# A change to a kernel

A Trainium2 kernel in raw Bass. Each change is traced through the code before it is run; then its result is given, and at the end why.

## The inputs

From the reference program:

~~~python
D_MODEL = 1024
BATCH = 1
SEQ = 256
DEPTH = 2
DEC_BATCH = 1
DEC_SEQ = 256
PAST_LEN = 128
GRID_W = 64
Q_BLOCK = 128
ROPE_THETA = 10000.0
EPS = 1e-6
N_HEADS_A = 8
N_KV_HEADS_A = 2
HEAD_DIM_A = 64
N_HEADS_B = 8
QK_NOPE_DIM = 64
QK_ROPE_DIM = 32
V_DIM_B = 64
Q_LORA = 256
KV_LORA = 128
WIDTH_A = N_HEADS_A * HEAD_DIM_A
WIDTH_B = N_HEADS_B * V_DIM_B
D_MIX = WIDTH_A + WIDTH_B
KV_WIDTH_A = N_KV_HEADS_A * HEAD_DIM_A
D_IN = WIDTH_A + 2 * KV_WIDTH_A + Q_LORA + KV_LORA + QK_ROPE_DIM
D_FF = 2816
CONV_W = 3
N_MOD = 6
kernel_name = "hybrid_gqa_mla_convffn_encoder"
_drawn_inputs = setup_inputs
def setup_inputs(seed: int = 0) -> dict:
    key = jax.random.key(seed)
    ks = jax.random.split(key, 24)
    f32 = jnp.float32
    def nrm(k, shape, scale):
        return jax.random.normal(k, shape, f32) * scale
    def gain(k, shape):
        return 1.0 + 0.02 * jax.random.normal(k, shape, f32)
    return {
        "x_prompt": nrm(ks[0], (BATCH, SEQ, D_MODEL), 1.0),
        "x_sample": nrm(ks[1], (DEC_BATCH, DEC_SEQ, D_MODEL), 1.0),
        "c_prompt": nrm(ks[2], (BATCH, D_MODEL), 1.0),
        "c_sample": nrm(ks[3], (DEC_BATCH, D_MODEL), 1.0),
        "w_ada": nrm(ks[4], (DEPTH, D_MODEL, N_MOD * D_MODEL), 0.02),
        "b_ada": nrm(ks[5], (DEPTH, N_MOD * D_MODEL), 0.01),
        "g_attn": gain(ks[6], (DEPTH, D_MODEL)),
        "w_in": nrm(ks[7], (DEPTH, D_MODEL, D_IN), D_MODEL ** -0.5),
        "g_q_a": gain(ks[8], (DEPTH, HEAD_DIM_A)),
        "g_k_a": gain(ks[9], (DEPTH, HEAD_DIM_A)),
        "g_cq": gain(ks[10], (DEPTH, Q_LORA)),
        "w_uq": nrm(ks[11], (DEPTH, Q_LORA, N_HEADS_B * (QK_NOPE_DIM + QK_ROPE_DIM)), Q_LORA ** -0.5),
        "g_ckv": gain(ks[12], (DEPTH, KV_LORA)),
        "w_ukv": nrm(ks[13], (DEPTH, KV_LORA, N_HEADS_B * (QK_NOPE_DIM + V_DIM_B)), KV_LORA ** -0.5),
        "g_out_a": gain(ks[14], (DEPTH, WIDTH_A)),
        "g_out_b": gain(ks[15], (DEPTH, WIDTH_B)),
        "w_o": nrm(ks[16], (DEPTH, D_MIX, D_MODEL), D_MIX ** -0.5),
        "g_ffn": gain(ks[17], (DEPTH, D_MODEL)),
        "w_up": nrm(ks[18], (DEPTH, D_MODEL, 2 * D_FF), D_MODEL ** -0.5),
        "conv_w": nrm(ks[19], (DEPTH, CONV_W, 2 * D_FF), CONV_W ** -0.5),
        "conv_b": nrm(ks[20], (DEPTH, 2 * D_FF), 0.01),
        "w_down": nrm(ks[21], (DEPTH, D_FF, D_MODEL), D_FF ** -0.5),
        "g_final": gain(ks[22], (D_MODEL,)),
    }
def setup_inputs(seed=0):
    import zlib
    import numpy as np
    out = dict(_drawn_inputs(seed))
    spreads = {}
    factors = {'g_attn': 8.0,
     'g_q_a': 8.0,
     'g_k_a': 8.0,
     'g_cq': 8.0,
     'g_ckv': 6.842,
     'g_out_a': 7.082,
     'g_out_b': 7.209,
     'g_ffn': 5.532,
     'conv_b': 8.0,
     'g_final': 2.821}
    for name, (base, spread) in spreads.items():
        noise = np.random.default_rng([zlib.crc32(name.encode()), seed]).standard_normal(out[name].shape)
        drawn = base * np.exp(spread * noise) if base else spread * noise
        out[name] = __import__('jax').numpy.asarray(drawn.astype(out[name].dtype))
    for name, factor in factors.items():
        out[name] = (out[name] * factor).astype(out[name].dtype)
    return out
~~~

## The kernel

This version passes the check below. Parts that the changes do not touch are left out, as marked.

~~~python
from contextlib import ExitStack
import concourse.bass as bass
import numpy as np
from concourse import mybir
F32 = mybir.dt.float32
F32R = mybir.dt.float32r
ALU = mybir.AluOpType
ACT = mybir.ActivationFunctionType
AX_X = mybir.AxisListType.X
P = 128
D_MODEL = 1024
DEPTH = 2
SEQ = 256
NSEQ = 2
T = NSEQ * SEQ
TT = T // P
KD = D_MODEL // P
# ... lines 18 to 29 left out
FT = D_FF // P
N_MOD = 6
# ... lines 32 to 38 left out
CHUNKS = [(C_Q, HEADS * HD, 2), (C_CQ, Q_LORA + KV_LORA + ROT, 2), (C_K, 2 * KV_HEADS * HD, 4)]
# ... lines 40 to 44 left out
S_IN = 0
S_UQ = S_IN + 10
S_UKV = S_UQ + 2
# ... lines 48 to 55 left out
SLOTS = _at
# ... lines 57 to 60 left out
PC_GCQ = PC_GOUT + KD
PC_GCKV = PC_GCQ + 2
PC_BADA = PC_GCKV + 1
PC_CW = PC_BADA + N_MOD * KD
PC_CB = PC_CW + 3 * 2 * FT
NPC = PC_CB + 2 * FT
SHIFT_A, SCALE_A, GATE_A, SHIFT_F, SCALE_F, GATE_F = range(N_MOD)
PAIRS = [("a", s, (p, p + 4)) for s in range(NSEQ) for p in range(4)]
PAIRS += [("b", s, (h, h + 1)) for s in range(NSEQ) for h in range(0, HEADS, 2)]
NP = len(PAIRS)
NA = NP // 2
def pair_tile(j):
    group, _, heads = PAIRS[j]
    return heads[0] if group == "a" else KD // 2 + heads[0] // 2
N_EVENTS = 3 * KD // 2
SUM_BANK = (6, 6, 4)
GROUP_TILES = (range(TT), range(TT // 2), range(TT // 2, TT))
GROUP_AT = (0, TT, TT)
S_BANK, PT_BANK, QT_BANK, O_BANK = (0, 2), 4, 6, 7
QK_BLOCKS = [(0, 0, 8), (1, 8, 2)]
ORDER = [(0, SCALE_A), (0, SCALE_F), (0, GATE_A), (0, SHIFT_F), (0, GATE_F),
         (1, SHIFT_A), (1, SCALE_A), (1, GATE_A), (1, SCALE_F), (1, SHIFT_F), (1, GATE_F)]
READY = [(0, SCALE_A), (0, GATE_A), (0, SHIFT_F), (0, SCALE_F)] + ORDER[4:]
ADA_NUMBER = {v: n for n, v in enumerate(READY)}
ADA_RING = 4
STREAMED = (2, 3)
N_PE = KD * len(STREAMED)
STREAM_ENDS = [4 * a + 3 for a in range(len(STREAMED))]
DVE_SLOTS = [(n, j) for n in range(len(ORDER)) if n not in STREAMED for j in range(KD)]
K_PE = KD + KD // 2
def stream(n, j):
    if n in STREAMED:
        return K_PE + KD * STREAMED.index(n) + j
# ... lines 94 to 100 stand in the diff
N_UPD = TAIL + 2 * (KD - TAIL)
def ada_plan():
# ... lines 103 to 114 stand in the diff
ADA_TAKES = {key: n for key, _, n in ADA_PLAN}
ADA_SLOT_AT = [0] * KD + [at for _, at, n in ADA_PLAN for _ in range(n)]
N_ADA = KD * len(ORDER)
assert len(ADA_SLOT_AT) == N_ADA, len(ADA_SLOT_AT)
AHEAD = 2 * RING
def behind(k):
    at = ADA_SLOT_AT[k - ADA_RING]
    if k < KD + ADA_RING:
        return RING + k - KD
    attention = at - at % SLOTS + S_WO - 1
# ... lines 125 to 127 left out
assert ADA_BEHIND[-1] < DEPTH * SLOTS
def plan_banks(L, count):
# ... lines 130 to 149 left out
    for m in range(TAIL):
        take(("wo", m), m)
    for i in range(N_UPD - TAIL):
        take(("wo_half", i), HALF_BANKS[i % 3])
# ... lines 154 to 166 left out
def encoder_kernel(nc, x_t, x_rows, c_t, c_rows, w_slots, shift_slots, ada_slots, params, g_qk, g_fin, tables, q_table, ident_d, y_t):
    ctx = ExitStack()
    with ctx:
        base = [16512]
        def sem(name):
            return ctx.enter_context(nc.semaphore(name))
# ... lines 173 to 194 left out
        o_t = put("o_t", [P, KD, T])
# ... lines 196 to 206 left out
        eps = put("eps", [P, 1])
# ... lines 208 to 212 left out
        st_o = put("st_o", [P, 2, 8])
        nmx = put("nmx", [P, NP, 4])
        rsum = put("rsum", [P, NP, 4])
        rinv = put("rinv", [P, NP, 4])
# ... lines 217 to 260 left out
        ps = ctx.enter_context(nc.psum_tensor("ps", [P, 8, 512], F32))
# ... lines 262 to 333 left out
        qt_full = sem("qt_full")
        s_full = sem("s_full")
        pt_full = sem("pt_full")
        o_full = sem("o_full")
        o_done = sem("o_done")
        pt_ready = sem("pt_ready")
        rows_scaled = sem("rows_scaled")
        o_summed = sem("o_summed")
# ... lines 342 to 351 stand in the diff
        mid_tap = sem("mid_tap")
        taps_done = sem("taps_done")
        sil_ready = sem("sil_ready")
        af_ready = sem("af_ready")
        a_hi_ready = sem("a_hi_ready")
        a_ready = sem("a_ready")
        y_done = sem("y_done")
        stored = sem("stored")
# ... lines 360 to 363 left out
        def wait_full(eng, L, key, plus=0):
            eng.wait_ge(full[bank(key)], n_use(L, key) + 1 + plus)
        def wait_free(eng, L, key, plus=0):
# ... lines 367 to 369 left out
        def event(e):
            if e < KD // 2:
                return e, slice(0, T), ga_hi[:, e, :], ga_lo[:, e, :]
            s, p = divmod(e - KD // 2, KD // 2)
            c = slice(s * SEQ, (s + 1) * SEQ)
            return KD // 2 + p, c, h_hi[:, p, c], h_lo[:, p, c]
        def sum_view(n):
            return ps[:, SUM_BANK[n], 0:T if n == 0 else SEQ]
# ... lines 378 to 382 left out
        def _(sp):
# ... lines 384 to 439 left out
            for n in range(RING, DEPTH * SLOTS):
# ... lines 441 to 445 left out
            for s, k0, k1 in stores:
                c = slice(s * SEQ, (s + 1) * SEQ)
# ... lines 448 to 451 left out
        def _(pool):
            nc.gpsimd.memset(ones[:], 1.0)
            nc.gpsimd.memset(eps[:], EPS)
# ... lines 455 to 458 left out
            def lo_quarter(j, n, q):
                if q == 0:
                    pool.wait_ge(hi_done, n + 1)
                c = slice(q * SLOT // 4, (q + 1) * SLOT // 4)
                nc.gpsimd.tensor_tensor(w_lo[:, j, c], w_raw[:, j, c], w_hi[:, j, c].bitcast(F32), ALU.subtract)
# ... lines 464 to 493 left out
            for L in range(DEPTH):
# ... lines 495 to 498 left out
                lo_slots(L * SLOTS + (RING if L == 0 else 0), L * SLOTS + S_WO + 1)
                if L + 1 < DEPTH:
                    head_tables(L + 1)
                def add_squares(j):
                    group, s, _ = PAIRS[j]
                    k, c = pair_tile(j), slice(s * SEQ, (s + 1) * SEQ)
                    total = (ssum if group == "a" else ssq_b)[:, c]
                    pool.wait_ge(o_done, NP * L + j + 1)
                    if k % 4 == 0:
                        nc.gpsimd.tensor_tensor(total, o_t[:, k, c], o_t[:, k, c], ALU.mult)
                    else:
                        nc.gpsimd.tensor_tensor(o_sq[:, 0, :], o_t[:, k, c], o_t[:, k, c], ALU.mult)
                        nc.gpsimd.drain()
# ... lines 512 to 523 stand in the diff
            mm = nc.tensor.matmul
            pe.sem_inc(slot_free, RING - 1)
            def slot(L, s):
                pe.wait_ge(split_done, L * SLOTS + s + 1)
                return (L * SLOTS + s) % RING
            def product(out, stat, mov, first, last, release=0):
                hh = mm(out, stat[0], mov[0], start=first, stop=False)
                hl = mm(out, stat[0], mov[1], start=False, stop=False)
# ... lines 532 to 559 left out
                for t in range(TT):
                    last = nc.tensor.transpose(ps[:, LAT_BANK[i], t * P:t * P + P], proj[:, t, i * P:i * P + P], ident[:])
                last.then_inc(full[LAT_BANK[i]], 1)
            def out_operand(k, c):
                return [r[:, k, c] for r in (ga_hi, ga_lo)] if k < KD // 2 else [r[:, k - KD // 2, c] for r in (h_hi, h_lo)]
            def out_part(L, m, ks, release=0):
                j = slot(L, S_WO + m)
                if 0 in ks:
# ... lines 568 to 575 stand in the diff
                    last.then_inc(full[bank(("wo", m))], 1)
            def half_out(L, m, s, release):
                key = ("wo_half", m - TAIL + s * (KD - TAIL))
                c = slice(s * SEQ, (s + 1) * SEQ)
                j = slot(L, S_WO + m)
                wait_free(pe, L, key)
                for k in range(KD):
                    last = product(ps[:, bank(key), c], [r[:, j, k * P:k * P + P] for r in (w_hi, w_lo)],
                                   out_operand(k, c), k == 0, k == KD - 1, release * int(k == 0))
                last.then_inc(full[bank(key)], 1)
            def half_down(L, m, s, release):
                g = len(GROUPS) - 1
                key = ("down_half", m - TAIL + s * (KD - TAIL))
                c = slice(s * SEQ, (s + 1) * SEQ)
# ... lines 590 to 608 left out
            def keep_warm(n, b):
                for _ in range(n):
                    mm(ps[:, b, P:2 * P], ones[:], ones[:], start=True, stop=True)
            def keep_warm_by_columns(b):
                two = ones[:].rearrange("p (o c) -> p o c", o=1).broadcast_to([P, 2, P])
                four = ones[:].rearrange("p (o c) -> p o c", o=1).broadcast_to([P, 4, P])
                for _ in range(4):
                    for u in range(2):
                        mm(ps[64 * u:64 * u + 64, b, 0:2 * P], ones[:, 0:64], two, start=True, stop=True)
                for _ in range(2):
# ... lines 619 to 639 left out
            for L in range(DEPTH):
# ... lines 641 to 647 left out
                def part(c, j, k, t, out, first, last, release=0):
                    _, width, n = CHUNKS[c]
# ... lines 650 to 691 left out
                for t in range(TT):
                    if t % 2 == 0:
                        wait_free(pe, L, ("kv", t // 2))
                    for k in range(KD):
                        if t == 0 and k % 4 == 0:
                            slot(L, S_IN + S_CHUNK[2] + k // 4)
                        j = (L * SLOTS + S_IN + S_CHUNK[2] + k // 4) % RING
# ... lines 699 to 719 left out
                for n in range(HEADS):
                    j = slot(L, S_UQ + n // 4)
# ... lines 722 to 741 left out
                def expand_keys(p):
                    j = (L * SLOTS + S_UKV) % RING
# ... lines 744 to 748 left out
                def fill(j):
                    _, s, heads = PAIRS[j]
                    pe.wait_ge(qt_ready, NA * L + j)
# ... lines 752 to 760 left out
                def scores(j):
                    group, s, heads = PAIRS[j]
                    c = slice(s * SEQ, (s + 1) * SEQ)
                    if group == "a":
                        pe.wait_ge(qt_ready, NA * L + j + 1)
# ... lines 766 to 771 left out
                    else:
                        pe.wait_ge(exp_ready, 4 * (NP * L + j - 1))
                    if j == NA:
                        pe.wait_ge(krt_ready, L + 1)
                    for q in range(2):
                        if group == "a":
                            parts = [(q_t[:, j % 2, q * P:q * P + P], ka_t[:, c])]
                        else:
                            p, at = heads[0] // 2, s * SEQ + q * P
                            parts = [(qn[:, p, at:at + P], kn[:, p, c]), (qr[:, p, at:at + P], kr_t[:, c])]
                        for n, (st, mv) in enumerate(parts):
                            for u in range(2):
                                r = slice(64 * u, 64 * u + 64)
                                last = mm(ps[:, S_BANK[j % 2] + u, q * SEQ:(q + 1) * SEQ], st[r], mv[r], start=n == 0,
                                          stop=n == len(parts) - 1)
                    last.then_inc(s_full, 1)
                def prob_transposes(j):
# ... lines 789 to 791 left out
                    pe.wait_ge(pt_ready, NP * L + j)
                    pe.wait_ge(rows_scaled, NP * L + j + 1)
# ... lines 794 to 801 left out
                def outputs(j):
                    group, s, heads = PAIRS[j]
                    if j == 0:
                        pe.wait_ge(va_ready, 2 * L + 2)
                        pe.wait_ge(free[O_BANK], n_use(L, ("key", 3)) + 1)
                    pe.wait_ge(o_done, NP * L + j)
                    if L == 0 and j < 4 * len(STREAMED):
                        stream_select(j)
                    pe.wait_ge(pt_ready, NP * L + j + 1)
                    for k in range(2):
                        for u in range(2):
                            v = va[:, 2 * s + k, u, :] if group == "a" else vb[:, 2 * s + k, heads[u], :]
                            last = mm(ps[64 * u:64 * u + 64, O_BANK, 0:SEQ], v, prob_t[:, j % 2, u, k, :],
                                      start=(k == 0), stop=(k == 1))
                    last.then_inc(o_full, 1)
                def group_sums(n):
                    pe.wait_ge(o_summed, (NP - 1) * L + (NA, NA + 4, NP - 1)[n])
                    if n == 0:
                        pe.wait_ge(qt_ready, NA * (L + 1))
                        pe.wait_ge(part_taken, 4 * len(STREAMED))
                    elif n == 1:
                        pe.wait_ge(on_ready, N_EVENTS * L + KD // 2)
                    else:
                        pe.wait_ge(last_sq, L + 1)
                    total = ssum if n == 0 else ssq_b
                    for t in GROUP_TILES[n]:
                        at = ps[:, SUM_BANK[n], t:t + 1]
                        last = mm(at, total[:, t * P:t * P + P], ones[:, 0:1], start=True, stop=n < 2)
                        if n == 2:
# ... lines 831 to 837 stand in the diff
                                  ident[:], start=True, stop=True)
                    last.then_inc(group_full, 1)
                def stream_products(h):
                    if h == 0:
                        pe.wait_ge(c_padded, 1)
                    if h + 2 < NA:
                        pe.wait_ge(qt_ready, h + 3)
                    pe.wait_ge(part_taken, h)
# ... lines 846 to 856 left out
                        last = mm(stream_sums(h // 4)[:, at:at + NSEQ], part_sb(h)[:, f * P:f * P + P], sel, start=True,
                                  stop=True)
                    last.then_inc(stream_full, 1)
                expand_values(0)
                fill(0)
                expand_values(1)
                for i in range(NP + 3):
                    if i < NP:
# ... lines 865 to 870 stand in the diff
                        expand_keys(0)
                    if i == 1:
                        expand_keys(1)
                        expand_keys(2)
                    if i == 2:
                        expand_keys(3)
                    if i == NP + 1:
                        out_part(L, 0, (0, 1))
# ... lines 879 to 892 stand in the diff
                out_part(L, 1, range(KD // 2))
                group_sums(2)
                out_part(L, 2, range(KD // 2))
                group_spread(2)
                out_part(L, 3, range(KD // 2))
                for m in range(TAIL):
                    out_part(L, m, range(KD // 2, KD), int(m > 0))
                norm_tail(2 * L + 1, lambda m, s, release: half_out(L, m, s, release))
                for g, n in enumerate(GROUPS):
                    peeled = 0
                    if g == 0:
                        peeled = 1
                        def up_part(s, i, half, k, release):
                            c = slice(s * SEQ, (s + 1) * SEQ)
                            key = ("up", 0, i, half)
                            j = (L * SLOTS + S_UP[0] + 2 * i + half) % RING
# ... lines 909 to 931 left out
                    with pe.Fori(peeled, n // 2) as it:
                        for e in range(2):
                            for half in range(2):
                                key = ("up", g, e, half)
                                pe.wait_ge(split_done, 4 * it + (L * SLOTS + S_UP[g] + 2 * e + half + 1))
                                wait_free(pe, L, key, it)
                                j = (L * SLOTS + S_UP[g] + 2 * e + half) % RING
# ... lines 939 to 953 left out
        def _(act):
            A = nc.scalar.activation
            prepared = [0]
            def prepare(func):
                n = prepared[0]
                prepared[0] += 1
                A(unread[:, n:n + 1], eps[:], func)
            def root_of_norm(n, s):
                act.wait_ge(sums_full, 2 * (n - 1) + s + 1)
                A(root[:, 2 * s:2 * s + 2], ps[:, 6 + s, SEQ:SEQ + 2], ACT.Sqrt, bias=eps[:],
                  scale=1.0 / D_MODEL).then_inc(root_ready, 1)
            def make_h(n, s, k0, k1):
                L, half = divmod(n, 2)
                sh, sc = (SHIFT_A, SCALE_A) if half == 0 else (SHIFT_F, SCALE_F)
                c = slice(s * SEQ, (s + 1) * SEQ)
                if k0 == 0:
                    act.wait_ge(mod_ready, max(ADA_NUMBER[(L, sc)], ADA_NUMBER[(L, sh)]) + 1)
                for k in range(k0, k1):
                    act.wait_ge(xn_ready, 16 * n + 8 * s + k + 1)
                    A(h_hi[:, k, c], xn[:, k % 4, c], ACT.Identity, bias=mod[:, L, sh, k, s:s + 1]).then_inc(h_hi_ready, 1)
            def square(n, e):
# ... lines 975 to 977 left out
                m, c = e, slice(0, T)
                if e >= TAIL:
                    s, m = divmod(e - TAIL, KD - TAIL)
                    m, c = m + TAIL, slice(s * SEQ, (s + 1) * SEQ)
                A(sq_x[:, e % 2, c], x[:, m, c], ACT.Square).then_inc(sq_ready, 1)
            def norm(n, L, s_next):
                root_of_norm(n, 0)
                square(n, N_UPD - 4)
                split_hi(L, s_next)
                square(n, N_UPD - 3)
                if n == 2 * DEPTH:
                    square(n, N_UPD - 2)
                    square(n, N_UPD - 1)
                    root_of_norm(n, 1)
                    return
                make_h(n, 0, 0, 2)
                split_hi(L, s_next + 1)
                make_h(n, 0, 2, 3)
                square(n, N_UPD - 2)
                make_h(n, 0, 3, 4)
                split_hi(L, s_next + 2)
                make_h(n, 0, 4, 5)
                square(n, N_UPD - 1)
                make_h(n, 0, 5, 6)
                split_hi(L, s_next + 3)
                make_h(n, 0, 6, KD)
                root_of_norm(n, 1)
                make_h(n, 1, 0, KD)
            def hi_slot(j, n, landed):
                act.wait_ge(slot_free, n + 1)
                act.wait_ge(raw_landed[j], landed)
                nc.scalar.copy(w_hi[:, j, :], w_raw[:, j, :]).then_inc(hi_done, 1)
            def split_hi(L, s):
                n = L * SLOTS + s
                if n < DEPTH * SLOTS:
                    hi_slot(n % RING, n, 16 * (n // RING + 1))
# ... lines 1014 to 1021 stand in the diff
                nc.scalar.copy(hi, o_t[:, k, c]).then_inc(on_hi_ready, 1)
            act.wait_ge(c_landed, 32)
            A(c_row, c_row, ACT.Silu).then_inc(row_ready, 1)
            A(cact[:], cact[:], ACT.Silu).then_inc(c_ready, 1)
            act.wait_ge(const_ready, 1)
            for s in range(NSEQ):
                act.wait_ge(rows_full, s + 1)
                nc.scalar.copy(c_all[:, s, :].rearrange("p (b c) -> p b c", b=2), ps[:, 2 * s:2 * s + 2, :]
                               ).then_inc(c_rows_ready, 1)
            prepare(ACT.Sqrt)
            def square_rows(t):
                act.wait_ge(rows_landed[t], 16)
                A(x_tok[:, t, :], x_tok[:, t, :], ACT.Square, accum_out=st_o[:, 0, t:t + 1])
                nc.scalar.drain()
            def take_shift(j):
                act.wait_ge(shift_full, j + 1)
                A(mod[:, 0, SHIFT_A, j, :], ps[:, 4 + j % 2, 0:NSEQ], ACT.Identity,
                  bias=par[:, 0, PC_BADA + SHIFT_A * KD + j:PC_BADA + SHIFT_A * KD + j + 1])
# ... lines 1040 to 1047 left out
            A(root[:], st_o[:, 0, 0:TT], ACT.Sqrt, bias=eps[:], scale=1.0 / D_MODEL).then_inc(root_ready, 2)
            for k in range(KD):
                for s in range(NSEQ):
                    c = slice(s * SEQ, (s + 1) * SEQ)
                    act.wait_ge(xn_ready, 2 * k + s + 1)
                    A(h_hi[:, k, c], xn[:, k % 4, c], ACT.Identity,
                      bias=mod[:, 0, SHIFT_A, k, s:s + 1]).then_inc(h_hi_ready, 1)
# ... lines 1055 to 1061 left out
            for L in range(DEPTH):
                for s in range(4 if L > 0 else 5, 7):
                    split_hi(L, s)
                def root_of_heads(b):
                    _, h0, nh = QK_BLOCKS[b]
                    act.wait_ge(qk_ms, len(QK_BLOCKS) * L + b + 1)
                    A(qk_stat(1, h0, nh), qk_stat(0, h0, nh), ACT.Sqrt, bias=eps[:], scale=1.0 / HD).then_inc(qk_root, 1)
                def latent_hi(i):
                    wait_full(act, L, ("lat", i))
                    A(latent(0, i), latent_bank(i), ACT.Identity,
                      scale=par[:, L, PC_GCQ + i:PC_GCQ + i + 1]).then_inc(ct_hi_ready, 1)
                def take_keys_values(b):
                    wait_full(act, L, ("kv", b))
                    kv2 = ps[:, b, :].rearrange("p (t c) -> p t c", t=2)
                    A(sq_k[:, 2 * b:2 * b + 2, :], kv2[:, :, 0:P], ACT.Square).then_inc(qk_sq, 1)
                    nc.scalar.copy(va[:, 2 * b:2 * b + 2, :, 0:HD],
                                   kv2[:, :, P:2 * P].rearrange("p t (g d) -> p t g d", g=2)).then_inc(va_ready, 1)
                for t in range(TT):
                    wait_full(act, L, ("proj", 0, t))
                    A(sq_qk[:, t, :], ps[:, t, :], ACT.Square).then_inc(qk_sq, 1)
# ... lines 1082 to 1086 left out
                for t in range(TT):
                    wait_full(act, L, ("proj", 1, t))
                    A(junk[:, 0:Q_LORA], ps[:, 4 + t, 0:Q_LORA], ACT.Square, scale=Q_LORA ** -0.5,
                      accum_out=st_lat[:, 0, t:t + 1])
                    nc.scalar.drain()
                    A(junk[:, 0:KV_LORA], ps[:, 4 + t, Q_LORA:Q_LORA + KV_LORA], ACT.Square, scale=KV_LORA ** -0.5,
                      accum_out=st_lat[:, 0, 4 + t:5 + t])
                    nc.scalar.drain()
                A(st_lat[:, 1, :], st_lat[:, 0, :], ACT.Sqrt, bias=eps[:]).then_inc(lat_sq, 1)
                split_hi(L, 11)
                take_keys_values(0)
                for i in range(2):
                    latent_hi(i)
                take_keys_values(1)
                def take_nope(p):
                    key = ("uq", p)
                    wait_full(act, L, key)
                    A(qn[:, p, :], ps[:, bank(key), :], ACT.Identity, scale=QK_B ** -0.5).then_inc(free[bank(key)], 1)
# ... lines 1105 to 1111 stand in the diff
                latent_hi(2)
                split_hi(L, S_WO)
                wait_full(act, L, "kat")
                nc.scalar.copy(ka_t[:], ps[:, bank("kat"), :])
                nc.scalar.drain()
                act.sem_inc(free[bank("kat")], 1)
                act.sem_inc(ka_ready, 1)
                wait_full(act, L, "krt")
# ... lines 1120 to 1128 left out
                def take_transposes(j):
                    act.wait_ge(pt_full, NP * L + j + 1)
                    if j >= 2:
                        act.wait_ge(o_full, NP * L + j - 1)
                    nc.scalar.copy(prob_t[:, j % 2, :, :, :],
                                   ps[:, PT_BANK:PT_BANK + 2, :].rearrange("p u (k q) -> p u k q", k=2)
                                   ).then_inc(pt_ready, 1)
                take_values(0)
                take_values(1)
                for i in range(NP + 2):
                    if i == 0:
# ... lines 1140 to 1145 stand in the diff
                            A(prob[:, i % 2, c, :], ps[:, S_BANK[i % 2] + c // 2, (c % 2) * SEQ:(c % 2 + 1) * SEQ],
                              ACT.Exp, bias=nmx[:, i, c:c + 1], accum_out=rsum[:, i, c:c + 1]).then_inc(exp_ready, 1)
                    if L == 0 and 0 <= i - 1 < 4 * len(STREAMED):
                        act.wait_ge(ada_streamed, 2 * i)
                        if i - 1 >= 3:
                            act.wait_ge(stream_full, i - 3)
                        nc.scalar.copy(part_sb(i - 1), ps[:, QT_BANK, 0:SEQ]).then_inc(part_taken, 1)
                    if i == 4:
# ... lines 1154 to 1165 stand in the diff
                group_roots(L, 2)
                for e in range(KD, N_EVENTS):
                    output_hi(L, e)
                for e in range(N_UPD - 4):
                    square(2 * L + 1, e)
                    if e < TAIL:
                        split_hi(L, S_WO + 4 + e)
                norm(2 * L + 1, L, S_WO + KD)
                split_hi(L, S_UP[0] + 4)
                prepare(ACT.Silu)
                for g, n in enumerate(GROUPS):
                    first = sum(GROUPS[:g])
                    with act.Fori(0, n // 2) as it:
                        for e in range(2):
                            tile = L * FT + first + e
                            for half in range(2):
# ... lines 1182 to 1184 left out
                                A(u_sb[:, e, half, :], ps[:, bank(key), :], ACT.Identity,
                                  bias=par[:, L, bass.ds(ft + PC_CB, 1)],
                                  scale=par[:, L, bass.ds(ft + (PC_CW + 2 * FT), 1)]).then_inc(mid_tap, 1)
                            act.wait_ge(taps_done, 2 * it + (tile + 1))
                            A(sil[:, e, :], u_sb[:, e, 1, :], ACT.Silu).then_inc(sil_ready, 1)
                            act.wait_ge(af_ready, 2 * it + (tile + 1))
                            nc.scalar.copy(a_hi[:, bass.ds(2 * it + e, 1), :], af[:, e:e + 1, :]).then_inc(a_hi_ready, 1)
                            for half in range(2):
                                n0 = L * SLOTS + S_UP[g] + 5 + 2 * e + half
                                hi_slot(n0 % RING, RING * it + n0, 16 * it + 16 * (n0 // RING + 1))
                    if g < len(GROUPS) - 1:
                        with act.Fori(0, KD // 4) as it:
                            for e in range(4):
                                n0 = L * SLOTS + S_DOWN[g] + 5 + e
                                hi_slot(n0 % RING, RING * it + n0, 16 * it + 16 * (n0 // RING + 1))
                    else:
                        for e in range(N_UPD - 4):
                            if e < TAIL - 1:
                                split_hi(L, S_DOWN[g] + 5 + e)
                            if e == TAIL:
                                prepare(ACT.Sqrt)
                            square(2 * L + 2, e)
                        norm(2 * L + 2, L, S_DOWN[g] + KD)
        @block.vector
        def _(dve):
            V = nc.vector
            taken = [KD]
            def landed(n, j):
                dve.wait_ge(ada_landed[j % 4], 16 * (stream(n, j) // 4 + 1))
            def ada_at(L, key):
                for _ in range(ADA_TAKES.get((L,) + key, 0)):
                    n, j = DVE_SLOTS[taken[0]]
                    (ada_half_slot if n in HALVED else ada_slot)(n, j)
                    taken[0] += 1
            def ada_part(n, j, s):
                if s == 0:
                    landed(n, j)
                L, v = ORDER[n]
                V.scalar_tensor_tensor(out=ada_prod[:], in0=ada_raw[:, j % 4, :], scalar=1.0, in1=c_all[:, s, :],
                                       op0=ALU.mult, op1=ALU.mult, accum_out=mod[:, L, v, j, s:s + 1])
                V.drain()
                if s == NSEQ - 1:
                    dve.sem_inc(ada_used, 1)
                    if j == KD - 1:
                        finish(L, v, mod[:, L, v, :, :])
# ... lines 1230 to 1235 stand in the diff
                    V.tensor_copy(ps[:, 6 + s, :], c_all[:, s, 512 * half:512 * half + 512])
                V.drain()
                c_half[0] = half
            def ada_half_slot(n, q):
                L, v = ORDER[n]
                half = ada_half(n, q)
                if c_half[0] != half:
                    silu_to_psum(half)
# ... lines 1244 to 1256 left out
            def finish(L, v, total):
                m = mod[:, L, v, :, :]
                bias = par[:, L, PC_BADA + v * KD:PC_BADA + (v + 1) * KD]
                V.tensor_tensor(m, total, bias.rearrange("p (k o) -> p k o", o=1).broadcast_to([P, KD, NSEQ]), ALU.add)
# ... lines 1261 to 1269 left out
            def root_inverse(n, s):
                dve.wait_ge(root_ready, 2 * n + s + 1)
                V.reciprocal(rstd[:, 2 * s:2 * s + 2], root[:, 2 * s:2 * s + 2]).then_inc(rstd_ready, 1)
            def scaled(n, s, k):
                L, half = divmod(n, 2)
                c = slice(s * SEQ, (s + 1) * SEQ)
# ... lines 1276 to 1280 left out
            def residual(n, s, k):
                L, half = divmod(n, 2)
                c = slice(s * SEQ, (s + 1) * SEQ)
                dve.wait_ge(h_hi_ready, 16 * n + 8 * s + k + 1)
                V.scalar_tensor_tensor(out=h_lo[:, k, c], in0=xn[:, k % 4, c],
                                       scalar=mod[:, L, (SHIFT_A, SHIFT_F)[half], k, s:s + 1],
                                       in1=h_hi[:, k, c].bitcast(F32), op0=ALU.add, op1=ALU.subtract).then_inc(h_ready, 1)
# ... lines 1288 to 1293 left out
            def norm(n, key, half_key, gate, between):
                L = (n - 1) // 2
                def update(e):
                    s, m = divmod(e - TAIL, KD - TAIL)
                    update_half(L, half_key(e - TAIL), TAIL + m, gate, s)
                def first(k0, k1):
                    if n == 2 * DEPTH:
                        final(0, k0, k1)
                        return
                    for k in range(k0, k1):
                        scaled(n, 0, k)
                        if k > 0:
                            residual(n, 0, k - 1)
                for m in range(TAIL):
                    update_x(L, key(m), m, gate)
                    if m >= 1:
                        add_square(n, m - 1)
                    between(m)
# ... lines 1312 to 1317 stand in the diff
                root_inverse(n, 0)
                add_square(n, KD)
                update(KD + 1)
                first(0, 2)
                add_square(n, KD + 1)
                first(2, 3)
                update(KD + 2)
                first(3, 4)
                add_square(n, KD + 2)
                first(4, 5)
                update(KD + 3)
                first(5, 6)
                add_square(n, KD + 3)
                dve.sem_inc(ssum_ready, 1)
                first(6, KD)
                if n < 2 * DEPTH:
                    residual(n, 0, KD - 1)
                root_inverse(n, 1)
                if n < 2 * DEPTH:
                    second_sequence(n)
                else:
                    final(1, 0, KD)
            def final(s, k0, k1):
                c = slice(s * SEQ, (s + 1) * SEQ)
                if k0 == 0:
                    dve.wait_ge(roots_full, 4 * DEPTH + s + 1)
                    dve.wait_ge(loaded, 16 * N_LOADS)
# ... lines 1345 to 1354 stand in the diff
                    dve.wait_ge(group_full, 3 * L + e // (KD // 2) + 1)
                V.scalar_tensor_tensor(out=o_t[:, k, c], in0=o_t[:, k, c], scalar=par[:, L, PC_GOUT + k:PC_GOUT + k + 1],
                                       in1=sum_view(e // (KD // 2)), op0=ALU.mult, op1=ALU.mult).then_inc(on_ready, 1)
            def output_lo(L, e):
                k, c, hi, lo = event(e)
                dve.wait_ge(on_hi_ready, N_EVENTS * L + e + 1)
                V.tensor_tensor(lo, o_t[:, k, c], hi.bitcast(F32), ALU.subtract).then_inc(ot_ready, 1)
            def add_square(n, e):
                dve.wait_ge(sq_ready, N_UPD * (n - 1) + e + 1)
                c = slice(0, T)
                if e >= TAIL:
                    s = (e - TAIL) // (KD - TAIL)
                    c = slice(s * SEQ, (s + 1) * SEQ)
# ... lines 1368 to 1370 left out
            def update_half(L, key, m, v, s):
                wait_full(dve, L, key)
                c = slice(s * SEQ, (s + 1) * SEQ)
# ... lines 1374 to 1378 left out
            def update_x(L, key, k, v, plus=0, done=True):
                wait_full(dve, L, key, plus)
                for s in range(NSEQ):
                    c = slice(s * SEQ, (s + 1) * SEQ)
# ... lines 1383 to 1423 left out
            for k in range(KD):
                if k % 2 == 0:
                    dve.wait_ge(x_landed[k // 2], 16)
                for s in range(NSEQ):
                    c = slice(s * SEQ, (s + 1) * SEQ)
# ... lines 1429 to 1434 left out
                for s in range(NSEQ):
                    c = slice(s * SEQ, (s + 1) * SEQ)
                    dve.wait_ge(h_hi_ready, 2 * k + s + 1)
                    V.scalar_tensor_tensor(out=h_lo[:, k, c], in0=xn[:, k % 4, c], scalar=mod[:, 0, SHIFT_A, k, s:s + 1],
                                           in1=h_hi[:, k, c].bitcast(F32), op0=ALU.add,
                                           op1=ALU.subtract).then_inc(h_ready, 1)
            dve.sem_inc(mod_ready, 1)
            dve.wait_ge(par_landed, 32)
            for L in range(DEPTH):
                dve.wait_ge(tables_ready, L + 1)
                def latent_lo(i):
                    dve.wait_ge(ct_hi_ready, 3 * L + i + 1)
                    V.scalar_tensor_tensor(out=latent(1, i), in0=latent_bank(i),
                                           scalar=par[:, L, PC_GCQ + i:PC_GCQ + i + 1],
                                           in1=latent(0, i).bitcast(F32), op0=ALU.mult, op1=ALU.subtract)
# ... lines 1450 to 1480 left out
                def scale_heads(b):
                    w, h0, nh = QK_BLOCKS[b]
                    dve.wait_ge(qk_root, len(QK_BLOCKS) * L + b + 1)
                    V.reciprocal(qk_stat(0, h0, nh), qk_stat(1, h0, nh))
# ... lines 1485 to 1497 left out
                ada_at(L, ("in", 1))
                dve.wait_ge(lat_sq, L + 1)
                V.reciprocal(st_lat[:, 0, :], st_lat[:, 1, :])
# ... lines 1501 to 1520 left out
                ada_at(L, ("in", 2))
# ... lines 1522 to 1527 left out
                ada_at(L, ("in", 3))
# ... lines 1529 to 1552 left out
                def take_fill(j):
                    dve.wait_ge(qt_full, NA * L + j + 1)
                    if j >= 2:
                        dve.wait_ge(s_full, NP * L + j - 1)
# ... lines 1557 to 1559 left out
                def maxima(j):
                    b = S_BANK[j % 2]
                    dve.wait_ge(s_full, NP * L + j + 1)
# ... lines 1563 to 1576 left out
                def scale_rows(j):
                    dve.wait_ge(exp_ready, 4 * (NP * L + j + 1))
                    V.reciprocal(rinv[:, j, :], rsum[:, j, :])
# ... lines 1580 to 1583 left out
                def take_outputs(j):
                    _, s, _ = PAIRS[j]
                    k, c = pair_tile(j), slice(s * SEQ, (s + 1) * SEQ)
                    o = ps[:, O_BANK, 0:SEQ]
                    dve.wait_ge(o_full, NP * L + j + 1)
                    V.tensor_copy(o_t[:, k, c], o)
# ... lines 1590 to 1593 left out
                    if j == NP - 1:
                        V.tensor_tensor(o_sq[:, 1, :], o_t[:, k, c], o_t[:, k, c], ALU.mult).then_inc(last_sq, 1)
                take_fill(0)
                for i in range(NP + 1):
                    if i < NP:
                        maxima(i)
                    if i + 1 < NA:
# ... lines 1601 to 1605 left out
                        take_keys(1)
                    if i >= 1:
                        scale_rows(i - 1)
                    if i == 1:
                        take_keys(2)
                    if i == 2:
                        take_keys(3)
                    if i >= 3:
# ... lines 1614 to 1648 stand in the diff
                    def tile(i, quad):
                        e = i % 2
                        at = 4 * quad + (first + i)
                        for half in range(2):
                            key = ("up", g, i, half)
                            b = bank(key)
                            dve.wait_ge(mid_tap, 8 * quad + (2 * (L * FT + first + i) + half + 1))
# ... lines 1656 to 1671 left out
                        V.tensor_tensor(a_lo[:, lo_at, :], af[:, e:e + 1, :], a_hi[:, lo_at, :].bitcast(F32),
                                        ALU.subtract).then_inc(a_ready, 1)
                    for i in range(n):
                        tile(i % 4, i // 4)
                        ada_at(L, ("up", g, i))
# ... lines 1677 to 1679 left out
                    if g < len(GROUPS) - 1:
                        for m in range(KD):
                            update_x(L, ("down", g, m), m, GATE_F, done=False)
                            ada_at(L, ("down", g, m))
                norm(2 * L + 2, lambda m: ("down", len(GROUPS) - 1, m), lambda i: ("down_half", i), GATE_F, lambda m: None)
            assert taken[0] == len(DVE_SLOTS), taken
# ... lines 1686 to 1704 left out
def _pack(inp):
# ... lines 1706 to 1714 left out
    ada = ada[[L for L, _ in ORDER], [v for _, v in ORDER]]
    halved = ada.reshape(-1, KD // 2, 2, P, 2, SLOT // 2).transpose(0, 4, 1, 3, 2, 5).copy()
    for n in HALVED:
# ... lines 1718 to 1724 left out
    ada = np.stack([ada[n, j] for _, n, j in order])
    slots = np.zeros((DEPTH, SLOTS, P, SLOT), np.float32)
# ... lines 1727 to 1738 left out
        at = S_IN + S_CHUNK[c]
# ... lines 1740 to 1743 left out
    for s, w in enumerate((v[..., :NOPE], np.concatenate([rot, swapped], -1))):
        slots[:, S_UQ + s] = w.reshape(DEPTH, 2, P, HEADS // 2, P).transpose(0, 2, 3, 1, 4).reshape(DEPTH, P, SLOT)
# ... lines 1746 to 1766 left out
    ins = {
        "x_t": x_t, "x_rows": x_rows, "c_t": c_t, "c_rows": cs, "w_slots": slots.reshape(DEPTH * SLOTS, P, SLOT),
# ... lines 1769 to 1784 left out
~~~

## The check

Each version is built for the chip and then run in the instruction-level simulator with its race detector on. The run must end, and the outputs must be finite and agree with the reference within bounds. A version can fail by a data race, a semaphore race, a deadlock, NaN or inf, wrong values, a read of memory that it has not written, or a refusal by the build. The simulator fills memory that was never written with NaN and refuses most reads of bytes that still belong to an earlier tile.

## Change 1, to the kernel above

~~~diff
--- before.py
+++ after.py
@@ -94,7 +94,7 @@
     i = DVE_SLOTS.index((n, j))
     return i if i < K_PE else i + N_PE
 PC_FIRST = PC_BADA + 2 * KD
-HALVED = (4, 5, 6, 7, 8, 9, 10)
+HALVED = (4, 5, 6, 7, 8, 10)
 def ada_half(n, q):
     return (n + q // 4) % 2
 TAIL = KD - 4
@@ -103,12 +103,13 @@
     plan = [(("in", 1), 6, 2), (("in", 2), S_UQ, 1), (("in", 3), S_UQ, 1)]
     plan += [(("stream", i), S_WO - 1, 1) for i in range(N_PE)]
     plan += [(("wo", m), S_WO + m, 1) for m in range(TAIL)]
-    ups = [[1, 2, 1, 2, 1, 2, 1, 2], [2, 2, 1, 2, 1, 2, 1, 2], [2, 2, 2, 2, 1, 0]]
+    ups = [[2, 1, 2, 1, 2, 1, 1, 1], [2, 2, 1, 2, 1, 2, 1, 1], [2, 2, 1, 1, 1, 0]]
     downs = [[0, 1, 1, 1, 1, 1, 1, 1], [0, 1, 1, 1, 1, 1, 1, 1], [0] * 8]
     for g in range(len(GROUPS)):
         plan += [(("up", g, i), S_UP[g] + 2 * i, n) for i, n in enumerate(ups[g])]
         plan += [(("down", g, m), S_DOWN[g] + m, n) for m, n in enumerate(downs[g])]
     plan = [((0,) + key, at, n) for key, at, n in plan]
+    plan += [((1, "in", n), SLOTS + at, takes) for n, at, takes in ((1, 6, 2), (2, S_UQ, 1), (3, S_UQ, 1))]
     plan += [((1, "up", 0, i), SLOTS + S_UP[0] + 2 * i, 1) for i in range(GROUPS[0])]
     return plan
 ADA_PLAN = ada_plan()
@@ -342,10 +343,10 @@
         last_sq = sem("last_sq")
         group_sum = sem("group_sum")
         group_root = sem("group_root")
-        group_inverted = sem("group_inverted")
         group_full = sem("group_full")
         on_ready = sem("on_ready")
         on_hi_ready = sem("on_hi_ready")
+        ga_ready = sem("ga_ready")
         ot_ready = sem("ot_ready")
         x_upd = sem("x_upd")
         sq_ready = sem("sq_ready")
@@ -512,12 +513,22 @@
                         nc.gpsimd.tensor_tensor(total, total, o_sq[:, 0, :], ALU.add)
                     nc.gpsimd.drain()
                     pool.sem_inc(o_summed, 1)
+                def output_lo(e):
+                    _, _, hi, lo = event(e)
+                    pool.wait_ge(on_hi_ready, N_EVENTS * L + e + 1)
+                    nc.gpsimd.tensor_tensor(lo, o_t[:, e, :], hi.bitcast(F32), ALU.subtract)
+                    nc.gpsimd.drain()
+                    pool.sem_inc(ga_ready, 1)
                 for i in range(NP + 1):
                     if i >= 2:
                         add_squares(i - 2)
+                    if i >= NP - 1:
+                        output_lo(i - NP + 1)
                     if 2 <= i < 14:
                         n = L * SLOTS + S_WO + 1 + (i - 2) // 4
                         lo_quarter(n % RING, n, (i - 2) % 4)
+                for e in (2, 3):
+                    output_lo(e)
                 lo_slots(L * SLOTS + S_WO + 4, L * SLOTS + SLOTS)
         @block.tensor
         def _(pe):
@@ -568,8 +579,10 @@
                     wait_free(pe, L, ("wo", m))
                     pe.wait_ge(exp_ready, 4 * (NP * (L + 1) - int(m < 2)))
                 for k in ks:
-                    last_event = k if k < KD // 2 else k + KD // 2
-                    pe.wait_ge(ot_ready, N_EVENTS * L + last_event + 1)
+                    if k < KD // 2:
+                        pe.wait_ge(ga_ready, KD // 2 * L + k + 1)
+                    else:
+                        pe.wait_ge(ot_ready, KD * L + k + 1)
                     last = product(ps[:, bank(("wo", m)), :], [r[:, j, k * P:k * P + P] for r in (w_hi, w_lo)],
                                    out_operand(k, slice(0, T)), k == 0, k == KD - 1, release * int(k == ks[0]))
                 if KD - 1 in ks:
@@ -831,7 +844,7 @@
                             last = mm(at, o_sq[:, 1, t % 2 * P:t % 2 * P + P], ones[:, 0:1], start=False, stop=True)
                     last.then_inc(group_sum, 1)
                 def group_spread(n):
-                    pe.wait_ge(group_inverted, 3 * L + n + 1)
+                    pe.wait_ge(group_root, 3 * L + n + 1)
                     for t in GROUP_TILES[n]:
                         at = (t - GROUP_TILES[n][0]) * P
                         last = mm(ps[:, SUM_BANK[n], at:at + P], st_o[:, 0, GROUP_AT[n] + t:GROUP_AT[n] + t + 1].broadcast_to([P, P]),
@@ -865,6 +878,8 @@
                         scores(i)
                     if i + 1 < NA:
                         fill(i + 1)
+                    if i == NA + 5:
+                        group_spread(0)
                     if i == 0:
                         expand_values(2)
                         expand_values(3)
@@ -879,14 +894,12 @@
                         group_sums(1)
                     if 0 <= i - 2 < NP:
                         prob_transposes(i - 2)
+                    if 0 <= i - 3:
+                        outputs(i - 3) if i < NP + 2 else None
                     if L == 0 and 0 <= i - 1 < 4 * len(STREAMED):
                         stream_products(i - 1)
-                    if 0 <= i - 3:
-                        outputs(i - 3) if i < NP + 2 else None
                     if i == NA + 3:
                         group_sums(0)
-                    if i == NA + 4:
-                        group_spread(0)
                 out_part(L, 0, (2, 3))
                 group_spread(1)
                 outputs(NP - 1)
@@ -1014,8 +1027,10 @@
             def group_roots(L, n):
                 act.wait_ge(group_sum, 3 * L + n + 1)
                 tiles = GROUP_TILES[n]
-                A(st_o[:, 1, GROUP_AT[n] + tiles[0]:GROUP_AT[n] + tiles[-1] + 1], ps[:, SUM_BANK[n], tiles[0]:tiles[-1] + 1], ACT.Sqrt,
-                  bias=eps[:], scale=1.0 / 512).then_inc(group_root, 1)
+                at = slice(GROUP_AT[n] + tiles[0], GROUP_AT[n] + tiles[-1] + 1)
+                A(st_o[:, 1, at], ps[:, SUM_BANK[n], tiles[0]:tiles[-1] + 1], ACT.Ln, bias=eps[:], scale=1.0 / 512)
+                nc.scalar.drain()
+                A(st_o[:, 0, at], st_o[:, 1, at], ACT.Exp, scale=-0.5).then_inc(group_root, 1)
             def output_hi(L, e):
                 k, c, hi, _ = event(e)
                 act.wait_ge(on_ready, N_EVENTS * L + e + 1)
@@ -1105,7 +1120,7 @@
                 take_nope(0)
                 root_of_heads(1)
                 take_nope(1)
-                prepare(ACT.Exp)
+                nc.scalar.preload_act_table_set("natural_log_exp_and_others")
                 split_hi(L, S_UKV)
                 take_nope(2)
                 take_nope(3)
@@ -1140,6 +1155,8 @@
                         take_values(2)
                     if i >= 2:
                         take_transposes(i - 2)
+                    if i == NA + 4:
+                        group_roots(L, 0)
                     if i < NP:
                         act.wait_ge(max_ready, NP * L + i + 1)
                         for c in range(4):
@@ -1154,12 +1171,11 @@
                         split_hi(L, S_WO + 2)
                     if i == 8:
                         split_hi(L, S_WO + 3)
-                    if i == NA + 4:
-                        group_roots(L, 0)
-                    if NA + 6 <= i < NA + 10:
-                        output_hi(L, i - NA - 6)
+                    if i in (NP - 2, NP - 1):
+                        output_hi(L, i - NP + 2)
                     if i == NP:
-                        prepare(ACT.Sqrt)
+                        output_hi(L, 2)
+                        output_hi(L, 3)
                 group_roots(L, 1)
                 for e in range(KD // 2, KD):
                     output_hi(L, e)
@@ -1230,6 +1246,15 @@
             def ada_slot(n, j):
                 for s in range(NSEQ):
                     ada_part(n, j, s)
+            half_taken = [0]
+            def ada_halves(L, parts):
+                if L > 0:
+                    return
+                for _ in range(parts):
+                    n, j = DVE_SLOTS[taken[0]]
+                    ada_part(n, j, half_taken[0])
+                    taken[0] += half_taken[0]
+                    half_taken[0] = 1 - half_taken[0]
             c_half = [None]
             def silu_to_psum(half):
                 for s in range(NSEQ):
@@ -1312,6 +1337,7 @@
                 for e in range(TAIL, KD):
                     update(e)
                     add_square(n, e - 1)
+                    between(e)
                 add_square(n, KD - 1)
                 dve.sem_inc(ssum_ready, 1)
                 update(KD)
@@ -1345,10 +1371,6 @@
                 for k in range(k0, k1):
                     V.scalar_tensor_tensor(out=x[:, k, c], in0=x[:, k, c], scalar=gfin[:, k:k + 1], in1=ps[:, 6 + s, 0:SEQ],
                                            op0=ALU.mult, op1=ALU.mult).then_inc(y_done, 1)
-            def group_inverse(L, n):
-                dve.wait_ge(group_root, 3 * L + n + 1)
-                tiles = slice(GROUP_AT[n] + GROUP_TILES[n][0], GROUP_AT[n] + GROUP_TILES[n][-1] + 1)
-                V.reciprocal(st_o[:, 0, tiles], st_o[:, 1, tiles]).then_inc(group_inverted, 1)
             def output_scaled(L, e):
                 k, c, _, _ = event(e)
                 if e % (KD // 2) == 0:
@@ -1614,35 +1636,23 @@
                         take_outputs(i - 3)
                     if L == 0 and i in (0,):
                         pad_c()
-                    if i == NA + 4:
-                        group_inverse(L, 0)
-                    if i == NA + 5:
-                        output_scaled(L, 0)
-                        output_scaled(L, 1)
-                    if i == NA + 6:
-                        output_scaled(L, 2)
-                    if i == NA + 7:
-                        output_lo(L, 0)
+                    if NA + 5 <= i < NP:
+                        output_scaled(L, i - NA - 5)
+                    if i == NP - 1:
                         output_scaled(L, 3)
-                    if i == NP:
-                        output_lo(L, 1)
-                        output_lo(L, 2)
                 take_outputs(NP - 2)
-                output_lo(L, 3)
-                group_inverse(L, 1)
                 for e in range(KD // 2, KD):
                     output_scaled(L, e)
                 take_outputs(NP - 1)
                 for e in range(KD // 2, KD):
                     output_lo(L, e)
-                group_inverse(L, 2)
                 for e in range(KD, N_EVENTS):
                     output_scaled(L, e)
                 for e in range(KD, N_EVENTS):
                     output_lo(L, e)
                 V.memset(ssum[:], 0.0)
                 V.drain()
-                norm(2 * L + 1, lambda m: ("wo", m), lambda i: ("wo_half", i), GATE_A, lambda m: ada_at(L, ("wo", m)))
+                norm(2 * L + 1, lambda m: ("wo", m), lambda i: ("wo_half", i), GATE_A, lambda m: ada_halves(L, (1, 1, 1, 2, 1, 1, 1, 0)[m]))
                 c_half[0] = None
                 for g, n in enumerate(GROUPS):
                     first = sum(GROUPS[:g])
~~~

### Trace

1. Hunks in order.
- `HALVED` loses 9: DVE ada branch and `_pack`.
- `ups` is lowered and four `(1, "in", n)` takes are added: `ADA_PLAN`, `ADA_TAKES`, `ADA_SLOT_AT`.
- Semaphore `group_inverted` is removed and `ga_ready` added.
- Pool gains `output_lo(e)` for e = 0..3 (reads `o_t` and `ga_hi`, writes `ga_lo`), inside its pair loop and after it.
- `out_part` waits `ga_ready` for k < 4 and `KD * L + k + 1` on `ot_ready` otherwise.
- `group_spread` waits `group_root`, and group 0's spread moves to i = NA+5, bank 6.
- `outputs(i - 3)` moves ahead of `stream_products`.
- `group_roots` becomes Ln, drain, Exp into `st_o[:, 0]`, with a table preload. Its call moves to before the exps at i = NA+4, and `output_hi(0..3)` moves to i = 14, 15, 16, 16.
- `ada_halves` and `between(e)` are added. `group_inverse` and the DVE `output_lo` of events 0..3 go, and `output_scaled(0..3)` moves to i = 13, 14, 15, 15.

2. Does the ada total still satisfy `assert len(ADA_SLOT_AT) == N_ADA`? `KD * len(ORDER)` is 88. The new sum is 8 initial + 4 (in) + 16 (stream) + 4 (wo) + 11 + 12 + 7 (ups) + 14 (downs) + 4 (layer 1 in) + 8 (layer 1 up) = 88. It closes on that assert.

3. Which slots meet which code? `taken` starts at 8. Layer 0 `in` takes n=1, j=0..3, and wo takes n=1, j=4..7. The FFN takes n=4 through n=9, j=3. Layer 1 `in` takes n=9, j=4..7, and layer 1 up takes n=10. So n=9 crosses into layer 1 attention, and dropping it from `HALVED` sends it to `ada_slot`, which reads `c_all` in SBUF and needs no silu copy in banks 6 and 7. Whether `ada_prod` shares bytes with an FFN buffer lies in left-out lines, so that stays open.

4. Do the half takes balance? The parts (1,1,1,2,1,1,1,0) sum to 8, which is four slots of two parts. `landed` is waited at s=0, `ada_used` rises at s=1, and j=7 reaches `finish` at m=6. That is before `first(0, 2)`, so `scaled` on the same engine comes after it. `make_h` on ACT waits `mod_ready` as before. No fault here; the placement of the DMA in `behind` is partly left out.

5. Is Ln/Exp ordered? `A(st_o[:, 1, at], ... ACT.Ln ...)`, `nc.scalar.drain()`, then Exp with scale -0.5 into `st_o[:, 0, at]`, then `group_root`. Exp(-0.5 ln v) is v^-0.5 and `eps` keeps v positive. PE overwrites bank 6 in `group_spread(0)` only after `group_root`, which follows the Ln read. The Trainium skill says one set, `natural_log_exp_and_others`, holds both functions. Whether `preload_act_table_set` accepts this call is not visible.

6. Walk group 0 with NP=16, NA=8, L=0. PE i=11 runs `group_sums(0)` after `outputs(8)`. ACT i=12 runs `group_roots(L, 0)` before exp(12). PE i=13 runs `scores(13)`, which needs only exps 0..11, then `group_spread(0)`. DVE i=13 runs `output_scaled(0)`, i=14 event 1, i=15 events 2 and 3. ACT i=14 runs `output_hi(0)`, i=15 `output_hi(1)`. Could ACT at i=12 block the sum it waits for? `outputs(8)` needs `pt_ready` 9, set at ACT i=10, and `o_done` 8, so that closes.

7. `ot_ready` now counts only DVE events 4..11, eight per layer. For k=4..7 the last event is k+4, the (k+1)-th of those eight, so `KD * L + k + 1` matches.

8. Now the new `ga_ready` path. Pool's loop is:
`for i in range(NP + 1):` / `if i >= 2: add_squares(i - 2)` / `if i >= NP - 1: output_lo(i - NP + 1)`.
- i=2: `add_squares(0)`.
- i=9: `add_squares(7)`.
- i=15: `add_squares(13)`, then `output_lo(0)`.
- i=16: `add_squares(14)`, then `output_lo(1)`.

After the loop come `output_lo(2)` and `output_lo(3)`. So `ga_ready` reaches 2 only after Pool has passed `add_squares(14)`.

9. What does `add_squares(14)` wait for? `pool.wait_ge(o_done, NP * L + j + 1)`, which is 15 in layer 0. `o_done` counts one per pair: `outputs(j)` itself waits `o_done, NP * L + j`, and layer 1 starts at NP. The fifteenth increment therefore belongs to `take_outputs(14)`, which DVE issues after its loop as `take_outputs(NP - 2)` and which waits `o_full, NP * L + j + 1` = 15. `o_full` rises once at the end of each PE `outputs(j)`, so 15 needs `outputs(14)`.

10. Where does PE issue `outputs(14)`? `outputs(i - 3)` gives 14 at i=17, where 17 < NP+2 holds. What precedes it in that trip? `if i == NP + 1:` is also i=17, with `out_part(L, 0, (0, 1))`, then `group_sums(1)`, `prob_transposes(15)`, and only then `outputs(14)`. The move of `outputs` puts it ahead of `stream_products` but still below `out_part`.

11. What does `out_part(L, 0, (0, 1))` need? `exp_ready` 4*(16-1)=60, which is met by exps 0..14. At k=0, `pe.wait_ge(ga_ready, KD // 2 * L + k + 1)` is 1: Pool i=15 needs `o_done` 14, from `outputs(13)` at PE i=16, and ACT's `output_hi(0)`. That one is met. At k=1 the wait is for 2, which is `output_lo(1)`.

12. The chain for k=1: PE stands at `ga_ready >= 2`. Pool stands at `o_done >= 15` in `add_squares(14)`. DVE stands at `o_full >= 15` in `take_outputs(14)`. The increment it needs comes from `outputs(14)`, behind PE's own wait. Could PE run past the wait? The Trainium skill says MATMULs start and complete in program order; only LDWEIGHTS is pulled ahead. Could Pool reach `output_lo(1)` first? Its `wait_ge` precedes it on the same stream. Could another increment feed `ga_ready`? The only `sem_inc(ga_ready, 1)` shown is in Pool's `output_lo`. The cycle holds on every schedule.

13. Did the old version have it? PE waited `ot_ready` 2 from DVE's `output_lo(L, 1)` at DVE i=16, where `take_outputs(13)` is the latest output needed. That lay ahead of `take_outputs(14)`, so no cycle existed. Moving the event onto Pool behind `add_squares(14)` creates it.

14. Remaining places: `group_sums(1)` waits `on_ready` 4, set at DVE i=15, which is reachable, and `st_o` columns 4..5 and 6..7 stay separate for groups 1 and 2. Neither fails earlier.

15. Ranking: the PE, Pool, DVE cycle in layer 0 is certain and is met before any output. The unseen aliasing of `ada_prod` (FFN, later) and the preload call are only possible faults. The forecast is a deadlock at the second k of `out_part(L, 0, (0, 1))`.

Verdict before the run: it deadlocks (chance of passing: 4 in 100).

### Result

The version deadlocked.

~~~text
DeadlockException: Deadlock detected!
simulate(): machine quiescent with 13 timeline(s) still parked — deadlock:
  Core 0: PL waits for DVE, DVE waits for PE, PE waits for PL.
  The program has branches, so an instruction said to be still to come may never run.
  Core 0: PL is stuck at I-919 (TensorTensor, kernel.py:511): o_done (Sem193) is 14 and must be >= 15. DVE I-9000 (Drain, just before kernel.py:1378) would add 1, but comes 1 instruction after I-8999, where DVE is stuck; 17 more instructions would add to it.
  Core 0: DVE is stuck at I-8999 (TensorCopy, kernel.py:1611): o_full (Sem192) is 14 and must be >= 15. PE I-2362 (Matmult, kernel.py:827) would add 1, but comes 19 instructions after I-2340, where PE is stuck; 17 more instructions would add to it.
  Core 0: PE is stuck at I-2340 (Matmult, kernel.py:541): ga_ready (Sem203) is 1 and must be >= 2. PL I-926 (Drain, just before kernel.py:519) would add 1, but comes 5 instructions after I-919, where PL is stuck; 6 more instructions would add to it.
  Core 0: SP is stuck at I-252 (DMACopy, ke
~~~

## Why change 1 failed

Another version passed the same check. Against the failing version:

~~~diff
--- before.py
+++ after.py
@@ -520,10 +520,10 @@
                     nc.gpsimd.drain()
                     pool.sem_inc(ga_ready, 1)
                 for i in range(NP + 1):
+                    if i >= NP - 1:
+                        output_lo(i - NP + 1)
                     if i >= 2:
                         add_squares(i - 2)
-                    if i >= NP - 1:
-                        output_lo(i - NP + 1)
                     if 2 <= i < 14:
                         n = L * SLOTS + S_WO + 1 + (i - 2) // 4
                         lo_quarter(n % RING, n, (i - 2) % 4)
~~~

The message shows the rule: each engine runs its own stream in order, so a wait holds back the increments that come after it. On Pool, trip i=16 issues `add_squares(14)` before `output_lo(1)`, and `add_squares` begins with `pool.wait_ge(o_done, NP * L + j + 1)`, here 15. `o_done` reaches 15 through `take_outputs(14)`, which waits `o_full` 15 from PE's `outputs(14)`. PE reaches that call at i=17, but in the same trip it first runs `out_part(L, 0, (0, 1))`, whose k=1 needs `ga_ready` 2, the increment behind Pool's own wait. The message names this ring: `o_done` 14 of 15, `o_full` 14 of 15, `ga_ready` 1 of 2.

In the kernel before the change, the lo part of event 1 ran on DVE at i=16, before `take_outputs(14)`.

The repair puts `output_lo(i - NP + 1)` ahead of `add_squares(i - 2)`. Event 1 then follows the pairs only up to `add_squares(13)`, which needs `o_done` 14, raised through DVE's `take_outputs(13)` after `outputs(13)` at PE i=16. Events 2 and 3 stay after the loop, and `out_part(L, 0, (2, 3))` comes after `outputs(14)`. This is a cure.

A chip would hang as well, since the Trainium skill's page on debugging hangs lists an unsatisfiable set of semaphore waits as a cause; not run.

The trace in hindsight. The deciding work is steps 8 to 12: Pool's order at i=16, the wait for `o_done` 15, PE's position at i=17, and the closed ring. The message shows the same three engines and the same counts.



Step 3 left `ada_prod` aliasing open on left-out lines, and step 5 left the `preload_act_table_set` call open. The repair changes neither, and the passing version carries both, so they did not fail the check there; that settles nothing about a chip.

To carry over. When a computation moves to another engine's stream, list the waits that now stand before it there, and check that none of them needs an instruction which the consumer issues only after waiting for the moved result.
